# A change to a kernel

A Trainium2 kernel in raw Bass. Each change is traced through the code before it is run; then its result is given, and at the end why.

## The inputs

From the reference program:

~~~python
D_MODEL = 1024
BATCH = 1
SEQ = 256
DEPTH = 1
HEAD_DIM = 64
ROT_DIM = HEAD_DIM // 4
ROPE_THETA = 500000.0
NORM_EPS = 1e-6
NEG_INF = -1e30
BIG = 1e30
A_HEADS = 8
A_BLOCK = 256
A_TOPK = 3
A_QBLOCK = 64
B_HEADS = 8
B_KV_HEADS = 2
B_GROUP = B_HEADS // B_KV_HEADS
CMP_LEN = 32
CMP_STRIDE = 16
CMP_HIDDEN = 256
SLC_BLOCK = 64
SLC_TOPN = 16
WINDOW = 512
B_QBLOCK = 64
PEER_HEADS = 8
PEER_NKEYS = 128
PEER_N = PEER_NKEYS * PEER_NKEYS
PEER_QDIM = 256
PEER_HALF = PEER_QDIM // 2
PEER_TOPK = 16
PEER_CHUNK = 128
A_WIDTH = A_HEADS * HEAD_DIM
B_WIDTH = B_HEADS * HEAD_DIM
B_KV_WIDTH = B_KV_HEADS * HEAD_DIM
N_BRANCH = 2
IN_COLS = 3 * A_WIDTH + B_WIDTH + 6 * B_KV_WIDTH + 3 * B_HEADS + N_BRANCH * D_MODEL
DEPTH_2 = 2
CHUNK = 64
MEM_LEN = 256
SGU_BLOCK = 128
A_GROUPS = 4
A_WIDTH_2 = D_MODEL // 2
A_GROUP_DIM = A_WIDTH_2 // A_GROUPS
POOL_WINDOWS = (2, 4, 8, 16)
B_WIDTH_2 = D_MODEL // 2
B_GROUP_DIM = B_WIDTH_2 // len(POOL_WINDOWS)
C_WIDTH = D_MODEL
CONV_K = 3
def setup_inputs(seed=0):
    out = dict(first_inputs(seed))
    for name, value in second_inputs(seed + 1).items():
        if name != "x":
            out[name + "_2"] = value
    return out
def setup_inputs(seed=0):
    import zlib
    import numpy as np
    out = dict(_drawn_inputs(seed))
    spreads = {}
    factors = {'b_merge': 3.157,
     'a_q_g': 4.745,
     'a_k_g': 4.021,
     'b_q_g': 4.045,
     'b_kc_g': 6.275,
     'b_ks_g': 5.648,
     'b_kw_g': 5.597,
     'cmp_pos_k': 4.902,
     'cmp_k_b1': 8.0,
     'cmp_k_b2': 8.0,
     'cmp_v_b1': 5.91,
     'cmp_v_b2': 3.634,
     'sgu_ln_g_2': 7.22,
     'sgu_ln_b_2': 25.642,
     'sgu_b_2': 3.167,
     'ffn_conv_b_2': 8.0,
     'pool_scale_2': 3.466}
    for name, (base, spread) in spreads.items():
        noise = np.random.default_rng([zlib.crc32(name.encode()), seed]).standard_normal(out[name].shape)
        drawn = base * np.exp(spread * noise) if base else spread * noise
        out[name] = __import__('jax').numpy.asarray(drawn.astype(out[name].dtype))
    for name, factor in factors.items():
        out[name] = (out[name] * factor).astype(out[name].dtype)
    return out
~~~

## The kernel

This version passes the check below. Parts that the changes do not touch are left out, as marked.

~~~python
from contextlib import ExitStack
import numpy as np
import concourse.bass as bass
from concourse import mybir
F32 = mybir.dt.float32
F16 = mybir.dt.float16
U32 = mybir.dt.uint32
ALU = mybir.AluOpType
ACT = mybir.ActivationFunctionType
AXX = mybir.AxisListType.X
P = 128
D = 1024
KT = D // P
T = 256
TT = T // P
# ... lines 16 to 19 left out
SLOT = 2048
RING = 4
HEAD = 64
# ... lines 23 to 31 left out
EXPERT_BLOCKS = 128
HALF_BLOCKS = EXPERT_BLOCKS // 2
SPARSE = 64
DENSE = T - SPARSE
GROUP = 8
GROUPS = DENSE // GROUP
PAIRS_HALF = 64
TOPK = 16
PH = 8
GSCALE = 4096.0
# ... lines 42 to 49 stand in the diff
            ("q1", 4), ("o1", 4), ("ffn1", 33)]
START, SLOTS = {}, 0
for _name, _n in SECTIONS:
    START[_name] = SLOTS
    SLOTS += _n
SMALL = {}
# ... lines 56 to 63 left out
N_SMALL = _at
FIRST = {"w_bgate": (0, KT * 24), "keys": (192, 2 * P), "cmp_w2": (448, 4 * HEAD)}
N_FIRST = 704
# ... lines 67 to 74 left out
STREAM_PART = 64
# ... lines 76 to 78 left out
        self.eng, self.sem, self.n, self.more = eng, sem, 0, 0
# ... lines 80 to 86 left out
def build(nc, streams, small_d, first_d, second_d, mem_d, x_d, u_rows, v_rows, kv_scratch, out_d):
    ctx = ExitStack()
    with ctx:
        def sb(name, shape, dt=F32):
            return ctx.enter_context(nc.sbuf_tensor(name, shape, dt))
        def sem(name):
            return ctx.enter_context(nc.semaphore(name))
# ... lines 94 to 96 left out
        small = sb("small", [P, N_SMALL])
# ... lines 98 to 107 left out
        dots = sb("sparse_dots", [P, 2, PAIRS_HALF])
        H_WORDS = EXPERT_BLOCKS * DENSE
        ARENA = H_WORDS + (6 * D if SPARSE else 0) + KT * T
        arena = sb("arena", [P, ARENA])
        ps = ctx.enter_context(nc.psum_tensor("ps", [P, 8, 512], F32))
# ... lines 113 to 116 left out
        class Area:
            at = 0
            def take(self, n):
                a, self.at = self.at, self.at + n
                assert self.at <= ARENA, self.at
                return arena[:, a:a + n]
        a1 = Area()
        first = a1.take(N_FIRST)
# ... lines 125 to 127 left out
        gb = a1.take(48).rearrange("p (i n) -> p i n", i=TT)
        gT = a1.take(16 * T).rearrange("p (j t) -> p j t", j=16)
        yT = a1.take(8 * T).rearrange("p (j t) -> p j t", j=8)
        mT = a1.take(8 * T).rearrange("p (j t) -> p j t", j=8)
        merge_tmp = a1.take(512)
        xn = a1.take(TT * D).rearrange("p (i n) -> p i n", i=TT)
# ... lines 134 to 143 stand in the diff
        vc2 = a1.take(P)
        kcT = a1.take(P)
        prob = a1.take(2 * 1024).rearrange("p (b k n) -> p b k n", b=2, k=4)
# ... lines 147 to 157 stand in the diff
        cand = a2.take(8 * 256).rearrange("p (h n) -> p h n", h=PH)
        pick = a2.take(2048)
        top_v = a2.take(16 * TOPK).rearrange("p (j k) -> p j k", j=16)
        top_i = a2.take(16 * TOPK).rearrange("p (j k) -> p j k", j=16)
        top_f = a2.take(16 * TOPK).rearrange("p (j k) -> p j k", j=16)
        val = a2.take(PH * TOPK).rearrange("p (h k) -> p h k", h=PH)
        pos_u = a2.take(PH * TOPK).rearrange("p (h k) -> p h k", h=PH)
        digit_u = a2.take(PH * TOPK)
        digit = a2.take(PH * TOPK)
        gate = a2.take(PH * TOPK).rearrange("p (h k) -> p h k", h=PH)
        gate_r = a2.take(2 * PH).rearrange("p (s h) -> p s h", s=2)
# ... lines 169 to 181 stand in the diff
            fetched = a3.take(4 * D).rearrange("p (b n) -> p b n", b=4)
            x_sparse = a3.take(D)
            sparse_sum = a3.take(D)
        xres_T = a3.take(KT * T).rearrange("p (k t) -> p k t", k=KT)
        H = arena[:, 0:H_WORDS].rearrange("p (n t) -> p n t", n=EXPERT_BLOCKS)
# ... lines 187 to 206 left out
        a5.at = mark2
# ... lines 208 to 213 left out
        a6.at = mark2
# ... lines 215 to 219 left out
        a7.at = mark2
# ... lines 221 to 224 left out
        slot_done = sem("slot_done")
# ... lines 226 to 228 left out
        dve_step, act_step, pool_step = sem("dve_step"), sem("act_step"), sem("pool_step")
# ... lines 230 to 232 left out
        x_ready = sem("x_ready")
# ... lines 234 to 246 left out
        gate_shift, gate_exp = sem("gate_shift"), sem("gate_exp")
# ... lines 248 to 253 left out
        x_sparse_psum, x_sparse_ready = sem("x_sparse_psum"), sem("x_sparse_ready")
        pairs_staged, pairs_in = sem("pairs_staged"), sem("pairs_in")
        row_in = [sem(f"row_in_{b}") for b in range(4)]
        dot_ready, dot_gelu, weight_ready = sem("dot_ready"), sem("dot_gelu"), sem("weight_ready")
# ... lines 258 to 262 left out
        y2_by_act, y2_by_dve = sem("y2_by_act"), sem("y2_by_dve")
# ... lines 264 to 269 stand in the diff
        ffn_g_copied, ffn_conv_ready, ffn_gelu, ffn_hid = (
# ... lines 271 to 279 left out
        def _(sp):
            for r in range(RING):
                sp.dma_start(ring[:, r, :], streams[0][r]).then_inc(loaded[r], 16)
            for part, stream in enumerate(streams):
                first_slot = part * STREAM_PART
                begin = RING if part == 0 else 0
                with sp.Fori(begin // RING, stream.shape[0] // RING) as n:
                    for r in range(RING):
                        sp.wait_ge(slot_done, n * RING + (first_slot - RING + r + 1))
                        sp.dma_start(ring[:, r, :], stream[n * RING + r]).then_inc(loaded[r], 16)
        @block.tensor
        def _(pe):
            pos = [0]
            def slot(section=None, k=0, more=0):
                n = pos[0]
                if section is not None:
                    assert n == START[section] + k, (section, k, n)
                pos[0] += 1
                pe.wait_ge(loaded[n % RING], 16 * (n // RING + 1) + more)
                return ring[:, n % RING, :]
            def feature_major(w, bank, act, tiles=(0, 1)):
                for t in tiles:
                    for k in range(KT):
                        ins = pe.matmul(ps[:, bank, t * T:(t + 1) * T],
                                        w[:, k * 2 * P + t * P:k * 2 * P + (t + 1) * P],
                                        act[:, k, :], start=(k == 0), stop=(k == KT - 1))
                return ins
            def token_major(w, bank0, act, k0, kn, first_k, last_k):
                for i in range(TT):
                    for k in range(kn):
                        ins = pe.matmul(ps[:, bank0 + i, :], act[:, k0 + k, i * P:(i + 1) * P],
                                        w[:, k * 512:(k + 1) * 512],
                                        start=(first_k and k == 0), stop=(last_k and k == kn - 1))
                return ins
            def model_out(section, bank0, act, wait=None):
                for s in range(4):
# ... lines 316 to 325 left out
                    ins.then_inc(slot_done, 1)
            def turn(n, src):
                for i in range(TT):
                    if n < 2:
                        pe.wait_ge(xn_ready, 2 * n + i + 1)
                    else:
                        pe.wait_ge(x_ready, 2 * (n - 2) + i + 1)
# ... lines 333 to 341 left out
            for c in range(5):
                if c >= 2:
                    pe.wait_ge(qkv_copied, 2 * (c - 1))
                for kh in range(2):
                    w = slot("proj", 2 * c + kh)
                    token_major(w, 4 + 2 * (c % 2), xT, 4 * kh, 4, kh == 0, kh == 1)\
                        .then_inc(slot_done, 1)
# ... lines 349 to 354 left out
            for s in range(2):
                w = slot("bc", s)
                feature_major(w, 1 + s, xT).then_inc(slot_done, 1)
            def merge_gates(section, s0):
                for s in range(4):
# ... lines 360 to 365 left out
                    feature_major(w, 3 if n % 2 == 0 else 0, xT).then_inc(slot_done, 1)
# ... lines 367 to 379 left out
            for kv in range(2):
                if kv == 1:
                    pe.wait_ge(qkT_ready, 7)
                for q in range(2):
# ... lines 384 to 390 left out
                    ins.then_inc(slot_done, 1)
# ... lines 392 to 402 left out
            def scores(u):
# ... lines 404 to 408 left out
                for r in range(2):
                    rows = slice(HEAD * r, HEAD * (r + 1))
                    bank = 2 * (u % 2) + r
                    if kind == "moba":
                        ins = pe.matmul(ps[:, bank, 0:n], qkT[rows, p, i * P:(i + 1) * P],
                                        qkT[rows, 4 + p, 0:n], start=True, stop=True)
                    else:
                        ins = pe.matmul(ps[:, bank, 0:2 * n].rearrange("q (b n) -> q b n", b=2),
# ... lines 417 to 423 stand in the diff
                kind, p, i = units[u]
# ... lines 425 to 436 left out
            def values(u):
# ... lines 438 to 450 left out
                else:
                    pe.matmul(ps[:, 7, c], vc2, pt[:, 8, :], start=True, stop=False, skip_group_check=True)
                    for r in range(2):
                        for b in range(2):
                            for kt in range(i + 1):
                                v0 = V_B + b * P + r * HEAD
                                ins = pe.matmul(ps[HEAD * r:HEAD * (r + 1), 7, c],
                                                qkv[:, kt, v0:v0 + HEAD],
# ... lines 459 to 467 stand in the diff
                    values(u - 2)
# ... lines 469 to 471 left out
            for s in range(4):
# ... lines 473 to 479 left out
                ins.then_inc(slot_done, 1)
            model_out("w_out", 0, mT, lambda s: pe.wait_ge(merged_ready, 2 * s + 4 if s < 2 else 2 * s + 2))
# ... lines 482 to 499 left out
            for h in range(PH):
                if h >= 2:
                    pe.wait_ge(pq_ready, h - 1)
                w = slot("peer_q", h)
                feature_major(w, 4 + h % 2, xT).then_inc(slot_done, 1)
# ... lines 505 to 528 stand in the diff
                for i in range(TT):
                    c = (k % 2) * T + i * P
                    ins = pe.transpose(ps[:, 4 + k // 2, c:c + P], xres[:, i, k * P:(k + 1) * P], ident)
            ins.then_inc(xres_T_psum, 1)
            base_u, base_v = START["peer_u"], START["peer_v"]
# ... lines 534 to 536 left out
            def up_block(w, o, n, first=False):
# ... lines 538 to 542 left out
                ins.then_inc(slot_done if o % 2 else expert_psum, 1)
            def down_block(w, o, n, last=False):
# ... lines 545 to 549 left out
                if o % 2:
                    ins.then_inc(slot_done, 1)
# ... lines 552 to 768 left out
        def _(act):
            act.dma_start(xres[:], x_d.rearrange("(i p) d -> p i d", p=P)).then_inc(x_in, 16)
            act.dma_start(small[:], small_d).then_inc(small_in, 16)
            act.dma_start(first, first_d).then_inc(first_in, 16)
# ... lines 773 to 778 left out
            for c in range(5):
                act.wait_ge(slot_done, START["proj"] + 2 * c + 2)
# ... lines 781 to 785 left out
            def merge_gates(section, s0):
                for s in range(4):
                    n = s0 + s
                    act.wait_ge(slot_done, START[section] + s + 1)
# ... lines 790 to 800 left out
            for kv in range(2):
                act.wait_ge(slot_done, START["cmp"] + 2 * kv + 2)
                for m in range(2):
                    a = SMALL["cmp_b1"][0] + 2 * kv + m
                    act.activation(hidT[:, kv, m, :], ps[:, (1, 4)[kv] + m, 0:P], ACT.Gelu_apprx_tanh,
                                   bias=small[:, a:a + 1]).then_inc(hid_ready, 1)
            merge_gates("mgate_b", 4)
            act.wait_ge(kcT_psum, 1)
            act.copy(kcT, ps[:, 1, 0:P]).then_inc(kcT_ready, 1)
# ... lines 810 to 824 left out
            def unit_turned(u):
# ... lines 826 to 831 left out
                for a in range(0, k, 4):
                    w = min(4, k - a) * P
                    ins = act.copy(pt[:, a * P:a * P + w], ps[:, 4 + a // 4, 0:w])
# ... lines 835 to 843 stand in the diff
            row_squares(1)
            if SPARSE:
                act.wait_ge(x_sparse_psum, 1)
                for hf in range(2):
                    ins = act.copy(x_sparse[:, hf * 512:(hf + 1) * 512], ps[:, hf, :])
                ins.then_inc(x_sparse_ready, 1)
            for h in range(PH):
# ... lines 851 to 874 stand in the diff
                    .then_inc(xres_T_ready, 1)
            def expert_act(n, b, m):
                if b == 0:
                    act.wait_ge(expert_psum, m + 1)
# ... lines 879 to 891 stand in the diff
            if SPARSE:
                act.wait_ge(dot_ready, PAIRS_HALF)
                act.activation(dots[:, 1, :], dots[:, 0, :], ACT.Gelu_apprx_tanh).then_inc(dot_gelu, 1)
# ... lines 895 to 900 left out
            for c in range(2):
                act.wait_ge(slot_done, START["ab_uv"] + 2 * c + 2)
# ... lines 903 to 905 left out
            for q in range(4):
                act.wait_ge(xt_psum, 8 + q + 1)
                act.copy(xres[:, q // 2, (q % 2) * 512:(q % 2 + 1) * 512], ps[:, q, :]).then_inc(xres_back, 1)
            for q in range(2):
                act.wait_ge(slot_done, START["ab_pool"] + q + 1)
                act.copy(pool_a[:, 2 * q:2 * q + 2, 16:PADT],
                         ps[:, q, :].rearrange("p (g t) -> p g t", g=2)).then_inc(xb_copied, 1)
            for q in range(2):
                act.wait_ge(pool_psum, q + 1)
                for g in range(2 * q, 2 * q + 2):
                    a = SMALL["pool_scale"][0] + g
                    act.activation(y2T[:, 4 + g, :], ps[:, q, (g % 2) * T:(g % 2 + 1) * T], ACT.Copy,
                                   scale=small[:, a:a + 1]).then_inc(y2_by_act, 1)
            def cross(layer):
                n0 = 8 * layer
                for s in range(4):
                    act.wait_ge(slot_done, START[f"q{layer}"] + s + 1)
# ... lines 923 to 932 left out
                def xturned(h):
# ... lines 934 to 936 left out
                    act.copy(xPT[:, h % 2].rearrange("p k t -> p (k t)"), ps[:, 2, :]).then_inc(xPT_ready, 1)
# ... lines 938 to 942 left out
            def feed_forward(layer):
                d0, b0 = FT * layer, START[f"ffn{layer}"]
                cv = SMALL["ffn_conv"][0] + layer * FT * 4
                def gate_copy(j, b, done, free=None):
                    act.wait_ge(slot_done, done)
                    if free is not None:
                        act.wait_ge(ffn_conv_ready, free)
                    act.copy(gpad[:, b, 2:T + 2], ps[:, b, T:2 * T]).then_inc(ffn_g_copied, 1)
                def gate_gelu(j, b, free=None):
# ... lines 952 to 954 left out
                    act.activation(gel[:, b, :], conv[:, b, :], ACT.Gelu_apprx_tanh,
                                   bias=small[:, bass.ds(cv + 3 + j * 4, 1)]).then_inc(ffn_gelu, 1)
# ... lines 957 to 986 left out
        def _(dve):
# ... lines 988 to 1009 left out
            def head_norm(grp):
# ... lines 1011 to 1015 left out
                src = qkv[:, :, c0:c0 + w]
# ... lines 1017 to 1060 left out
            for kv in range(2):
                dve.wait_ge(slot_done, START["bc"] + kv + 1)
                src = ps[:, 1 + kv, :].rearrange("p (g t) -> p g t", g=2)
# ... lines 1064 to 1080 left out
            dve.tensor_reduce(stat[:, 40:41], kcs[:, 1, :], AXX, ALU.add).then_inc(kc_square, 1)
# ... lines 1082 to 1087 left out
            def unit_max(u):
# ... lines 1089 to 1102 left out
                if kind == "nsa":
                    lo = 0
                    cm = SMALL["cmp_mask"][0] + HEAD * i
# ... lines 1106 to 1112 stand in the diff
                dve.tensor_scalar(softm[:, b, 8 + lo:8 + hi], softm[:, b, lo:hi], -QSCALE, None, ALU.mult)\
                    .then_inc(max_ready, 1)
# ... lines 1115 to 1150 left out
            for q in range(2):
                dve.wait_ge(slot_done, START["merge"] + 2 * q + 2)
# ... lines 1153 to 1160 left out
            dve.wait_ge(slot_done, START["w_out"] + 4)
            def add_out(bank0):
                for i in range(TT):
# ... lines 1164 to 1167 left out
                    dve.memset(mark_cell[:], 0.0).then_inc(x_ready, 1)
            add_out(0)
            rms_rows(1)
            for h in range(PH):
                dve.wait_ge(keys_psum, h + 1)
                dve.tensor_copy(sc[:, :, 2 * h:2 * h + 2, :],
                                ps[:, 6 + h % 2, :].rearrange("p (i s n) -> p i s n", i=TT, s=2))\
                    .then_inc(keys_copied, 1)
            dve.wait_ge(keys_copied, PH)
            ti = top_i.bitcast(U32)
            pu = pos_u.bitcast(U32)
            du = digit_u.bitcast(U32)
            for turn_no, i in enumerate(TILES):
                def top16(n, src, vals, idx):
                    for j in range(n):
                        ins = dve.max(vals[:, j, 0:8], src[:, j, :])
                    link(ins)
                    for j in range(n):
                        ins = dve.max_index(idx[:, j, 0:8], vals[:, j, 0:8], src[:, j, :])
                    link(ins)
                    for j in range(n):
                        ins = dve.match_replace(src[:, j, :], vals[:, j, 0:8], src[:, j, :], -3e38)
                    link(ins)
                    for j in range(n):
                        ins = dve.max(vals[:, j, 8:16], src[:, j, :])
                    link(ins)
                    for j in range(n):
                        ins = dve.max_index(idx[:, j, 8:16], vals[:, j, 8:16], src[:, j, :])
                    link(ins)
                top16(16, sc[:, i], top_v, ti)
                dve.tensor_copy(top_f.rearrange("p j k -> p (j k)"), ti.rearrange("p j k -> p (j k)"))
                tv = top_v.rearrange("p (h s) k -> p h s k", s=2)
                c4 = cand.rearrange("p h (a b) -> p h a b", a=TOPK)
                for h in range(PH):
                    ins = dve.tensor_tensor(c4[:, h], tv[:, h, 0, :].unsqueeze(2).to_broadcast([P, TOPK, TOPK]),
                                            tv[:, h, 1, :].unsqueeze(1).to_broadcast([P, TOPK, TOPK]), ALU.add)
                link(ins)
                top16(PH, cand, val, pu)
                dve.tensor_tensor(gate, val, val[:, :, 0:1].to_broadcast([P, PH, TOPK]), ALU.subtract)\
                    .then_inc(gate_shift, 1)
                pf = pu.rearrange("p h k -> p (h k)")
                tf = top_f.rearrange("p (h s) k -> p h s k", s=2)
                iota_a = sm("iota")[:, 0:TOPK]
                for s in range(2):
                    if s == 0:
                        link(dve.tensor_single_scalar(du, pf, 4, ALU.logical_shift_right))
                    else:
                        link(dve.tensor_single_scalar(du, pf, 15, ALU.bitwise_and))
                    link(dve.tensor_copy(digit, du))
                    pk = pick.rearrange("p (h k a) -> p h k a", h=PH, k=TOPK)
                    link(dve.tensor_tensor(pick.rearrange("p (n a) -> p n a", a=TOPK),
                                           digit.unsqueeze(2).to_broadcast([P, P, TOPK]),
                                           iota_a.unsqueeze(1).to_broadcast([P, P, TOPK]), ALU.is_equal))
                    for h in range(PH):
# ... lines 1222 to 1227 left out
                dve.wait_ge(gate_exp, turn_no + 1)
# ... lines 1229 to 1243 left out
                link(dve.tensor_scalar(gf, gf, GSCALE, None, ALU.mult))
                link(dve.tensor_copy(g16, gf))
                link(dve.tensor_copy(routed[:, i, 2, :], g16))
                dve.tensor_tensor(routed[:, i, 3, :], gf, routed[:, i, 2, :], ALU.subtract)\
                    .then_inc(routed_ready, 1)
            def row_dot(m, b, n):
                dve.wait_ge(row_in[b], n * 16 + 16)
                dve.tensor_tensor_reduce(fetched[:, b, :], fetched[:, b, :], x_sparse, 1.0, 0.0, ALU.mult, ALU.add,
                                         dots[:, 0, m:m + 1]).then_inc(dot_ready, 1)
            def row_add(m, b, n, first=False):
                dve.wait_ge(row_in[b], n * 16 + (PAIRS_HALF // 4 + 1) * 16)
                if first:
                    dve.tensor_scalar(sparse_sum, fetched[:, b, :], dots[:, 0, m:m + 1], None, ALU.mult)\
                        .then_inc(row_added, 1)
                else:
                    dve.wait_ge(row_added, m)
                    dve.scalar_tensor_tensor(sparse_sum, fetched[:, b, :], dots[:, 0, bass.ds(m, 1)], sparse_sum,
                                             ALU.mult, ALU.add).then_inc(row_added, 1)
            if SPARSE:
                dve.wait_ge(x_sparse_ready, 1)
                for m in range(PAIRS_HALF // 2):
                    row_dot(m, m % 4, m // 4)
            for n, i in enumerate(TILES):
                dve.wait_ge(routed_psum, n + 1)
                w = min(P, DENSE - i * P)
                dve.tensor_copy(sel16[:, :, i * P:i * P + w],
# ... lines 1270 to 1272 left out
            def one_hots(g, q, b, hf, first=False):
# ... lines 1274 to 1290 left out
            def mixed(m, hf, first=False):
                for g in range(per):
                    one_hots(m * per + g, hf * GROUPS + m * per + g, g % 2, hf, first=(hf == 0 and first and g < 2))
                    if g:
                        apply_gates(m * per + g - 1, hf * GROUPS + m * per + g - 1, (g - 1) % 2, hf)
                    if SPARSE:
                        for b in ((0,), (1, 2), (3,), (0,), (1, 2), (3,))[g]:
                            n = m * 2 + g // 3
                            if hf == 0:
                                row_dot(n * 4 + b + 32, b, n + 8)
                            else:
                                row_add(n * 4 + b, b, n, first=first and g == 0)
                apply_gates(m * per + per - 1, hf * GROUPS + m * per + per - 1, (per - 1) % 2, hf)
            for hf in range(2):
                dve.wait_ge(expert_gelu, HALF_BLOCKS * (hf + 1))
                if hf and SPARSE:
                    dve.wait_ge(pairs_in, 16)
                    dve.wait_ge(dot_gelu, 1)
                    dve.tensor_tensor(dots[:, 0, :], dots[:, 1, :], pairs[:, 1, :], ALU.mult).then_inc(weight_ready, 1)
                    dve.wait_ge(weight_ready, 1)
                mixed(0, hf, first=True)
                if hf == 0 and SPARSE:
                    for m in range(1, 4):
                        mixed(m, hf)
                else:
                    with dve.Fori(1, 4) as m:
                        step.more = (m - 1) * per
                        mixed(m, hf)
                    step.more = 0
                    step.n += per * 2
            if SPARSE:
                with dve.Fori(8, 16) as n:
                    for b in range(4):
                        row_add(n * 4 + b, b, n)
            base = START["ab_uv"]
            dve.wait_ge(peer_psum, 1)
            dve.memset(mark_cell[:], 0.0).then_inc(arena_free, 1)
            for q in range(4):
                dve.tensor_tensor(xT[:, 2 * q:2 * q + 2, :].rearrange("p k t -> p (k t)"),
                                  ps[:, 4 + q, :], xres_T[:, 2 * q:2 * q + 2, :].rearrange("p k t -> p (k t)"),
                                  ALU.add).then_inc(x2_ready, 1)
# ... lines 1332 to 1348 left out
            for i in range(TT):
# ... lines 1350 to 1354 left out
                dve.tensor_tensor(v, v, sgu_ln[:, 1, :], ALU.add).then_inc(uv_ready, 1)
# ... lines 1356 to 1379 left out
            def layer_norm(n, done):
                dve.wait_ge(slot_done, done)
# ... lines 1382 to 1432 left out
            def feed_forward(layer):
# ... lines 1434 to 1445 left out
                def hidden_tile(j, b, h, free=None):
                    dve.wait_ge(ffn_gelu, d0 + j + 1)
                    if free is not None:
                        dve.wait_ge(slot_done, free)
# ... lines 1450 to 1504 left out
        def _(pool):
# ... lines 1506 to 1516 left out
            for grp in range(4):
                n = 16 if grp < 3 else 8
                pool.wait_ge(qk_squares, grp + 1)
# ... lines 1520 to 1536 stand in the diff
                        bass.IndirectOffsetOnAxis(ap=pairs[:, 0, m:m + 1].bitcast(U32), axis=0),
                        bounds_check=EXPERT_BLOCKS * P - 1, oob_is_err=True).then_inc(row_in[b], 16)
                for m in range(PAIRS_HALF):
                    pool.wait_ge(slot_done, START["peer_u"] + m * HALF_BLOCKS // PAIRS_HALF * 7 // 8)
                    if m >= 4:
                        pool.wait_ge(dot_ready, m - 3)
                    fetch(u_rows, m, m % 4)
                for m in range(PAIRS_HALF):
                    pool.wait_ge(slot_done, START["peer_v"] + m * HALF_BLOCKS // PAIRS_HALF * 7 // 8)
                    if m < 4:
                        pool.wait_ge(dot_ready, PAIRS_HALF - 3 + m)
                    else:
                        pool.wait_ge(row_added, m - 3)
# ... lines 1550 to 1556 stand in the diff
            def ln_inverse(k):
                for i in range(TT):
# ... lines 1559 to 1563 left out
            pool.wait_ge(x_ready, 14)
            pool.dma_start(out_d.rearrange("(i p) d -> p i d", p=P), xres[:]).then_inc(out_stored, 16)
            pool.wait_ge(out_stored, 16)
def _slots_feature(w):
    m = w.shape[1] // 256
    return w.reshape(KT, P, m, 256).transpose(2, 1, 0, 3).reshape(m, P, SLOT)
def _slots_token(w):
    m = w.shape[1] // 512
    return w.reshape(2, 4, P, m, 512).transpose(3, 0, 2, 1, 4).reshape(2 * m, P, SLOT)
# ... lines 1573 to 1575 left out
def _stream(a):
    w_in = a["w_in"][0]
    cols, at = {}, 0
# ... lines 1579 to 1583 left out
    proj = np.concatenate([cols["aq"], cols["ak"], bq, cols["bks"], cols["bkw"], cols["av"],
                           cols["bvs"], cols["bvw"]], 1)
    bc = np.concatenate([cols["bkc"].reshape(D, 2, HEAD), cols["bvc"].reshape(D, 2, HEAD)], 1)
    bc = np.repeat(bc.reshape(D, 4, 1, HEAD), 2, 2).reshape(D, 512)
    mg = _slots_feature(cols["mgate"])
    cmp_w = [a[n][0].reshape(2, 8, P, 256).transpose(0, 2, 1, 3).reshape(2, P, SLOT)
# ... lines 1590 to 1593 left out
    merge = np.stack([ups[0][0], ups[1][0], ups[0][1], ups[1][1]])
    u_t = a["peer_u"][0].reshape(EXPERT_BLOCKS, P, KT, P).transpose(0, 3, 2, 1).reshape(EXPERT_BLOCKS, P, D)
    u_t = u_t.reshape(HALF_BLOCKS, 2, P, D).transpose(0, 2, 1, 3).reshape(HALF_BLOCKS, P, SLOT)
    v_r = a["peer_v"][0].reshape(HALF_BLOCKS, 2, P, D).transpose(0, 2, 1, 3).reshape(HALF_BLOCKS, P, SLOT)
    ab = a["ab_w_in_2"][0]
    kvs = []
    for layer in range(2):
        kv = a["xa_wkv_2"][layer]
        kvs += [_slots_feature(kv[:, 0:D]), _slots_token(kv[:, D:])]
    parts = [_slots_token(proj), _slots_feature(bc), mg[0:4], *cmp_w, mg[4:8], merge,
             _slots_rows(a["w_out"][0]), _slots_feature(a["peer_wq"][0]),
             *kvs, u_t, v_r,
             _slots_token(ab[:, 0:1024]), _slots_feature(ab[:, 1024:1536]), _slots_rows(a["ab_w_out_2"][0])]
    for layer in range(2):
        if layer == 1:
            c = a["c_w_in_2"][0].reshape(D, 3, KT, P).transpose(0, 2, 1, 3).reshape(D, 3 * D)
            parts += [_slots_feature(c), _slots_rows(a["c_w_out_2"][0])]
        parts += [_slots_feature(a["xa_wq_2"][layer]),
                  _slots_rows(a["xa_wo_2"][layer])]
        up = a["ffn_w_up_2"][layer].reshape(D, 2, FT, P).transpose(0, 2, 1, 3).reshape(D, 2 * FT * P)
# ... lines 1614 to 1621 left out
def _small(a):
    out = np.zeros((P, N_SMALL), np.float32)
    def put(name, v):
        at, n = SMALL[name]
# ... lines 1626 to 1672 left out
def kernel(**inputs):
# ... lines 1674 to 1678 left out
    parts = [stream[s:s + STREAM_PART] for s in range(0, SLOTS, STREAM_PART)]
# ... lines 1680 to 1688 left out
    kv_scratch = nc.dram_tensor("kv_scratch", (2, P, 2 * KT * T), F32, kind="Internal").ap()
# ... lines 1690 to 1693 left out
~~~

## The check

Each version is built for the chip and then run in the instruction-level simulator with its race detector on. The run must end, and the outputs must be finite and agree with the reference within bounds. A version can fail by a data race, a semaphore race, a deadlock, NaN or inf, wrong values, a read of memory that it has not written, or a refusal by the build. The simulator fills memory that was never written with NaN and refuses most reads of bytes that still belong to an earlier tile.

## Change 1, to the kernel above

~~~diff
--- before.py
+++ after.py
@@ -42,8 +42,8 @@
 FT = 22
 XH = 4
 XSCALE = 256.0 ** -0.5
-SECTIONS = [("proj", 10), ("bc", 2), ("mgate_a", 4), ("cmp", 4), ("mgate_b", 4), ("merge", 4),
-            ("w_out", 4), ("peer_q", 8), ("kv0", 8), ("kv1", 8), ("peer_u", HALF_BLOCKS), ("peer_v", HALF_BLOCKS),
+SECTIONS = [("proj", 10), ("bc", 2), ("mgate_a", 4), ("cmp", 4), ("mgate_b", 4),
+            ("kv0", 8), ("kv1", 8), ("merge", 4), ("w_out", 4), ("peer_q", 8), ("peer_u", HALF_BLOCKS), ("peer_v", HALF_BLOCKS),
             ("ab_uv", 4), ("ab_pool", 2), ("ab_out", 4),
             ("q0", 4), ("o0", 4), ("ffn0", 33),
             ("c_in", 12), ("c_out", 4),
@@ -134,10 +134,12 @@
         mark = a1.at
         qkv = a1.take(TT * PROJ).rearrange("p (i n) -> p i n", i=TT)
         qkT = a1.take(14 * T).rearrange("p (j t) -> p j t", j=14)
+        mark_kv = a1.at
         sq = a1.take(TT * 512).rearrange("p (i n) -> p i n", i=TT)
         rot = a1.take(TT * 8 * ROT)
         XT = a1.take(4 * T).rearrange("p (j t) -> p j t", j=4)
         flat = a1.take(2 * CJ * P).rearrange("p (k j n) -> p k j n", k=2, j=CJ)
+        mark_hid = a1.at
         hidT = a1.take(4 * P).rearrange("p (k m n) -> p k m n", k=2, m=2)
         kcs = a1.take(2 * HEAD).rearrange("p (k n) -> p k n", k=2)
         kc2 = a1.take(P)
@@ -147,11 +149,17 @@
         prob_c = a1.take(2 * P).rearrange("p (b n) -> p b n", b=2)
         PT = a1.take(2 * 1152).rearrange("p (b k n) -> p b k n", b=2, k=9)
         softm = a1.take(2 * 24).rearrange("p (b n) -> p b n", b=2)
+        a_kv = Area()
+        a_kv.at = mark_kv
+        kv_stage = a_kv.take(2 * KT * T)
+        k_stage = kv_stage[:, 0:KT * T].rearrange("p (k t) -> p k t", k=KT)
+        v_stage = kv_stage[:, KT * T:].rearrange("p (i n) -> p i n", i=TT)
+        mem_raw = a_kv.take(KT * T)
+        memT = mem_raw.rearrange("p (k t) -> p k t", k=KT)
+        assert a_kv.at <= mark_hid
         a2 = Area()
         a2.at = N_FIRST
         pqT = a2.take(16 * T).rearrange("p (j t) -> p j t", j=16)
-        mem_raw = a2.take(KT * T)
-        memT = mem_raw.rearrange("p (k t) -> p k t", k=KT)
         assert a2.at <= mark - TT * D
         a2.at = HALF_BLOCKS * DENSE
         sc = a2.take(TT * 16 * P).rearrange("p (i j n) -> p i j n", i=TT, j=16)
@@ -169,13 +177,7 @@
         gate16 = a2.take(PH * TOPK // 2)
         routed = a2.take(TT * 4 * P).rearrange("p (i j n) -> p i j n", i=TT, j=4)
         pairs_out = a2.take(2 * PAIRS_HALF).rearrange("p (s m) -> p s m", s=2)
-        if SPARSE:
-            assert a2.at <= H_WORDS
-            a2.at = H_WORDS
-        kv_stage = a2.take(2 * KT * T)
-        k_stage = kv_stage[:, 0:KT * T].rearrange("p (k t) -> p k t", k=KT)
-        v_stage = kv_stage[:, KT * T:].rearrange("p (i n) -> p i n", i=TT)
-        assert a2.at <= H_WORDS + 4 * D
+        assert a2.at <= H_WORDS
         a3 = Area()
         a3.at = H_WORDS
         if SPARSE:
@@ -264,6 +266,7 @@
         xb_copied, pooled_ready, pool_psum = sem("xb_copied"), sem("pooled_ready"), sem("pool_psum")
         xkv_ready, xq_ready = sem("xkv_ready"), sem("xq_ready")
         mem_in, kv_spilled, kv_in = sem("mem_in"), sem("kv_spilled"), sem("kv_in")
+        v_psum = sem("v_psum")
         xs_psum, xmax_ready, xexp_ready = sem("xs_psum"), sem("xmax_ready"), sem("xexp_ready")
         xprob_ready, xPT_psum, xPT_ready = sem("xprob_ready"), sem("xPT_psum"), sem("xPT_ready")
         xo_psum, xo_ready = sem("xo_psum"), sem("xo_ready")
@@ -417,7 +420,7 @@
                                         qkT[rows, 8 + p, i * P:(i + 1) * P],
                                         qkT[rows, 12:14, 0:n], start=True, stop=True)
                 if kind == "nsa":
-                    ins = pe.matmul(ps[:, 6, 0:P], qkT[:, 8 + p, i * P:(i + 1) * P], kcT,
+                    ins = pe.matmul(ps[:, 7, P:2 * P], qkT[:, 8 + p, i * P:(i + 1) * P], kcT,
                                     start=True, stop=True)
                 ins.then_inc(scores_psum, 1)
             def turn_probs(u):
@@ -459,9 +462,35 @@
                                                 pt[:, (2 * b + r) * (i + 1) + kt, :], start=False,
                                                 stop=(b == 1 and kt == i), skip_group_check=True)
                 ins.then_inc(y_psum, 1)
+            v_slots = {}
+            def memory_chunk(n):
+                layer, c = n // 8, n % 8
+                name = f"kv{layer}"
+                if n:
+                    pe.wait_ge(xkv_ready, n)
+                if c < 4:
+                    w = slot(name, c)
+                    feature_major(w, 6, memT).then_inc(slot_done, 1)
+                    return
+                half, i = (c - 4) // 2, c % 2
+                if i == 0:
+                    for kh in range(2):
+                        v_slots[kh] = slot(name, 4 + 2 * half + kh)
+                for kh in range(2):
+                    for k in range(4):
+                        ins = pe.matmul(ps[:, 6, :], memT[:, 4 * kh + k, i * P:(i + 1) * P],
+                                        v_slots[kh][:, k * 512:(k + 1) * 512],
+                                        start=(kh == 0 and k == 0), stop=(kh == 1 and k == 3))
+                    if i == 1:
+                        ins.then_inc(slot_done, 1)
+                if i == 0:
+                    ins.then_inc(v_psum, 1)
             for u in range(NU + 2):
                 if u < NU:
                     scores(u)
+                    if u == 0:
+                        pe.wait_ge(mem_in, 16)
+                    memory_chunk(u)
                 if 1 <= u <= NU:
                     turn_probs(u - 1)
                 if u >= 2:
@@ -505,24 +534,8 @@
                 if h >= 1:
                     key_scores(h - 1)
             key_scores(PH - 1)
-            def memory_kv(layer):
-                for s in range(4):
-                    if s >= 2:
-                        pe.wait_ge(xkv_ready, 6 * layer + s - 1)
-                    w = slot(f"kv{layer}", s)
-                    feature_major(w, s % 2, memT).then_inc(slot_done, 1)
-                for c in range(2):
-                    for kh in range(2):
-                        w = slot(f"kv{layer}", 4 + 2 * c + kh)
-                        if kh == 0:
-                            pe.wait_ge(xkv_ready, 6 * layer + 3 + c)
-                        token_major(w, 2 * (1 - c), memT, 4 * kh, 4, kh == 0, kh == 1).then_inc(slot_done, 1)
-                pe.wait_ge(xkv_ready, 6 * layer + 6)
-            pe.wait_ge(mem_in, 16)
             if SPARSE:
                 pe.wait_ge(x_sparse_ready, 1)
-            memory_kv(0)
-            memory_kv(1)
             pe.wait_ge(x_ready, 2)
             pe.wait_ge(keys_copied, PH)
             for k in range(KT):
@@ -835,9 +848,27 @@
                 if kind == "nsa":
                     ins = act.copy(pt[:, 8 * P:9 * P], ps[:, 2 * (u % 2), 0:P])
                 ins.then_inc(probT_ready, 1)
+            def memory_copy(n):
+                layer, c = n // 8, n % 8
+                base = START[f"kv{layer}"]
+                half, i = (c - 4) // 2, c % 2
+                if c < 4:
+                    act.wait_ge(slot_done, base + c + 1)
+                elif i == 0:
+                    act.wait_ge(v_psum, 2 * layer + half + 1)
+                else:
+                    act.wait_ge(slot_done, base + 4 + 2 * half + 2)
+                if layer and c in (0, 4):
+                    act.wait_ge(kv_spilled, 16 if c == 0 else 32)
+                if c < 4:
+                    dst = k_stage[:, 2 * c:2 * c + 2, :].rearrange("p k t -> p (k t)")
+                else:
+                    dst = v_stage[:, i, half * 512:(half + 1) * 512]
+                act.copy(dst, ps[:, 6, :]).then_inc(xkv_ready, 1)
             for u in range(NU + 1):
                 if u < NU:
                     unit_exp(u)
+                    memory_copy(u)
                 if u >= 1:
                     unit_turned(u - 1)
             act.wait_ge(x_ready, 2)
@@ -851,24 +882,6 @@
                 act.wait_ge(slot_done, START["peer_q"] + h + 1)
                 act.copy(pqT[:, 2 * h:2 * h + 2, :].rearrange("p j t -> p (j t)"), ps[:, 4 + h % 2, :])\
                     .then_inc(pq_ready, 1)
-            def memory_kv(layer):
-                if layer:
-                    act.wait_ge(kv_spilled, 16)
-                for s in range(4):
-                    act.wait_ge(slot_done, START[f"kv{layer}"] + s + 1)
-                    act.copy(k_stage[:, 2 * s:2 * s + 2, :].rearrange("p k t -> p (k t)"), ps[:, s % 2, :])\
-                        .then_inc(xkv_ready, 1)
-                for c in range(2):
-                    act.wait_ge(slot_done, START[f"kv{layer}"] + 4 + 2 * c + 2)
-                    for i in range(TT):
-                        ins = act.copy(v_stage[:, i, c * 512:(c + 1) * 512], ps[:, 2 * (1 - c) + i, :])
-                    ins.then_inc(xkv_ready, 1)
-            act.wait_ge(mem_in, 16)
-            for i in range(TT):
-                memory_kv(i)
-                act.wait_ge(gate_shift, i + 1)
-                g = gate.rearrange("p h k -> p (h k)")
-                act.activation(g, g, ACT.Exp).then_inc(gate_exp, 1)
             act.wait_ge(xres_T_psum, 1)
             for q in range(4):
                 act.copy(xres_T[:, 2 * q:2 * q + 2, :].rearrange("p k t -> p (k t)"), ps[:, 4 + q, :])\
@@ -879,13 +892,21 @@
                 else:
                     act.wait_ge(slot_done, m + (START["peer_u"] + 1))
                 act.activation(H[:, n, :], ps[:, b, 0:DENSE], ACT.Gelu_apprx_tanh).then_inc(expert_gelu, 1)
-            with act.Fori(0, HALF_BLOCKS // 2) as n:
+            g = gate.rearrange("p h k -> p (h k)")
+            at = 0
+            for i, stop in enumerate((9, 20)):
+                with act.Fori(at, stop) as n:
+                    for b in range(2):
+                        expert_act(n * 2 + b, b, n)
+                at = stop
+                act.wait_ge(gate_shift, i + 1)
+                act.activation(g, g, ACT.Exp).then_inc(gate_exp, 1)
+            with act.Fori(at, HALF_BLOCKS // 2) as n:
                 for b in range(2):
                     expert_act(n * 2 + b, b, n)
             act.wait_ge(sel_ready, 2)
             if SPARSE:
                 act.wait_ge(pairs_in, 16)
-            act.wait_ge(kv_spilled, 32)
             with act.Fori(HALF_BLOCKS // 2, EXPERT_BLOCKS // 2) as n:
                 for b in range(2):
                     expert_act(n * 2 + b, b, n)
@@ -1106,7 +1127,7 @@
                     for r in range(2):
                         c = HEAD * r
                         dve.tensor_tensor_reduce(prob_c[:, b, HEAD * r:HEAD * (r + 1)],
-                                                 ps[:, 6, c:c + HEAD], small[:, cm:cm + HEAD], 1.0, -3e38,
+                                                 ps[:, 7, P + c:P + c + HEAD], small[:, cm:cm + HEAD], 1.0, -3e38,
                                                  ALU.add, ALU.max, softm[:, b, r:r + 1])
                 hi = 2 + 2 * nb
                 step.link(dve.memset(mark_cell[:], 0.0))
@@ -1520,17 +1541,21 @@
                 inv_root(stat[:, 24:24 + n], stat[:, 8:8 + n], n, 1.0 / HEAD, NORM_EPS).then_inc(qk_rstd, 1)
             pool.wait_ge(kc_square, 1)
             inv_root(stat[:, 41:42], stat[:, 40:41], 1, 1.0 / HEAD, NORM_EPS).then_inc(kc_rstd, 1)
+            pool.wait_ge(slot_done, START["cmp"] + 4)
+            pool.dma_start(mem_raw, mem_d).then_inc(mem_in, 16)
+            HALF_KV = KT * T
+            for n in range(4):
+                pool.wait_ge(xkv_ready, 4 * (n + 1))
+                if n:
+                    pool.wait_ge(kv_spilled, 16 * n)
+                part = slice(HALF_KV * (n % 2), HALF_KV * (n % 2 + 1))
+                pool.dma_start(kv_scratch[n // 2][:, part], kv_stage[:, part]).then_inc(kv_spilled, 16)
             row_inverse(1)
-            pool.wait_ge(x_ready, 2)
-            pool.dma_start(mem_raw, mem_d).then_inc(mem_in, 16)
-            for layer in range(2):
-                pool.wait_ge(xkv_ready, 6 * (layer + 1))
-                pool.dma_start(kv_scratch[layer], kv_stage).then_inc(kv_spilled, 16)
             if SPARSE:
                 pool.wait_ge(pairs_staged, 2)
                 pool.dma_start(pairs[0:SPARSE], pairs_out[SPARSE:P]).then_inc(pairs_in, 16)
                 pool.wait_ge(pairs_in, 16)
-                pool.wait_ge(kv_spilled, 32)
+                pool.wait_ge(kv_spilled, 64)
                 def fetch(table, m, b):
                     pool.indirect_dma_start(
                         fetched[:, b, :], None, table,
@@ -1550,7 +1575,7 @@
                     fetch(v_rows, m, m % 4)
             pool.wait_ge(arena_free, 1)
             pool.dma_start(second[:, 0:N_SECOND_EARLY], second_d[:, 0:N_SECOND_EARLY]).then_inc(second_early_in, 16)
-            pool.wait_ge(kv_spilled, 32)
+            pool.wait_ge(kv_spilled, 64)
             pool.dma_start(kv_all.rearrange("p (l n) -> p l n", l=2), kv_scratch.rearrange("l p n -> p l n"))\
                 .then_inc(kv_in, 16)
             pool.dma_start(second[:, N_SECOND_EARLY:], second_d[:, N_SECOND_EARLY:]).then_inc(second_ln_in, 16)
~~~

### Trace

1. The diff, in order.
 - `SECTIONS`: `kv0` and `kv1` move from after `peer_q` to before `merge`, so the `START` values change.
 - Area a1: `mark_kv`, `mark_hid`; new area `a_kv` holds `kv_stage` (4096 words) and `mem_raw` (2048 words).
 - Area a2 loses `mem_raw` and `kv_stage`.
 - New semaphore `v_psum`.
 - Compressed scores move from bank 6, columns 0:P, to bank 7, columns P:2P, on PE and in the DVE read.
 - PE: `memory_chunk(u)` joins the attention loop and writes bank 6; the old `memory_kv` goes.
 - ACT: `memory_copy(u)` joins; the old `memory_kv` goes; the gate Exp moves into the expert loop at trips 9 and 20; a `kv_spilled` wait goes.
 - Pool: `mem_in` load, then four half spills of 16 increments each; the later waits become 64.

2. Slot numbers. The prefix is `proj` 10, `bc` 2, `mgate_a` 4, `cmp` 4, `mgate_b` 4, which is 24 slots. After the change `kv0` starts at 24, `kv1` at 32, `merge` at 40, `w_out` at 44, `peer_q` at 48 and `peer_u` at 56. Before, `merge` was 24, `w_out` 28, `peer_q` 32, `kv0` 40, `kv1` 48 and `peer_u` 56. Only the 32 slots 24 to 55 are permuted, and totals are unchanged.

3. PE consumption order. The loop calls `slot("kv0", 0)` when `pos[0]` is 24, and the assertion `n == START[section] + k` holds. Chunks 0 to 3 take slots 24 to 27. Chunk 4 takes slots 28 and 29, chunk 6 takes 30 and 31. Layer 1 takes 32 to 39. This assertion compares two counters inside the builder; it does not inspect the weights that occupy the slot.

4. Are the ring counts sound for the held V slots? At chunk 4, slots 28 and 29 are both waited for. Neither is released until chunk 5, where each `kh` has `ins.then_inc(slot_done, 1)`. Two held slots fit in `RING = 4`, and slot 29 was refilled after slot 25 was released by chunk 1. The loader can proceed; this closes. ACT waits `base + 4 + 2 * half + 2`, that is 30 for the first half, exactly the count after chunk 5. For chunk 4 it waits `v_psum` 1, incremented on the last matmul of that chunk.

5. Is bank 6 reused safely? `memory_chunk(n)` waits `xkv_ready` at least n, and each `memory_copy` increments it once. Chunk 1 waits 1, chunk 8 waits 8, chunk 15 waits 15. PE therefore writes bank 6 only after ACT has emptied it. Single-bank use is ordered by those lines.

6. Does the staging handshake match? Pool spills part 0 after `xkv_ready` 4, part 1 after 8, part 0 again after 12, part 1 after 16, with `kv_spilled` reaching 16, 32, 48, 64. ACT waits 16 before overwriting K for layer 1 and 32 before overwriting V. Pool waits on the prior spill before issuing each next one, so 16 and 32 are full counts for completed transfers, as the Trainium skill's DMA page requires. Fetches and the final `kv_all` load wait 64. Closed.

7. Could the staging placement break? `sq` is 1024 words, `rot` 256, `XT` 1024, and `flat` must supply at least 3840 for the assertion; `CJ` is left out. `mem_raw` falls in `flat`, and Pool waits `START["cmp"] + 4`, after the final compressed matmuls. `kcs` and `hidT` lie above `mark_hid`. Last uses of `sq` and `rot` are in left-out lines, so nothing is claimed about them.

8. Could the moved Exp deadlock? ACT processes 9 pairs, 18 blocks, then waits `gate_shift` 1. PE's first-half up blocks need `xT`, slots and ACT's GELU, while DVE's top-k needs `keys_copied` and no expert result in the printed lines. DVE waits `gate_exp` 1 only after incrementing `gate_shift`. The second pause is at 20 pairs, below the 32 pairs of the first half. No printed cycle appears. Blocks 0 to 39 lie below `HALF_BLOCKS * DENSE`, where `sc` begins.

9. Bank 7 now carries both `values` output `ps[:, 7, c]` and compressed scores at P:2P. Can `scores(u)` meet the reader of the unit u-3 output? PE issues it directly after `values(u - 3)`. The scores wait lines 404 to 408, the definition of `c` and the output reader are left out. The Trainium skill's PSUM page says that engines on one bank and quadrant collide even at different addresses, so an order is needed; whether a hidden wait supplies it cannot be decided from the print. It stays a possible race.

10. Who fills slots 24 to 55 in DRAM? `_stream` builds `parts = [_slots_token(proj), _slots_feature(bc), mg[0:4], *cmp_w, mg[4:8], merge,` then `_slots_rows(a["w_out"][0]), _slots_feature(a["peer_wq"][0]),` then `*kvs, u_t, v_r,`. No hunk alters that list. Its order is `merge` at 24 to 27, `w_out` at 28 to 31, `peer_wq` at 32 to 39, the memory weights at 40 to 55. The Sync queue loads `stream[n * RING + r]` sequentially and knows no section name.

11. Consequence by example. `memory_chunk(0)` multiplies `memT` with slot 24, which is the first `merge` weight. Chunk 4 uses slots 28 and 29, `w_out` rows. Layer 1 is projected by `peer_wq`. In the other direction the `merge` section reads slots 40 to 43, memory K weights of layer 0; `w_out` reads its V weights; `peer_q` reads layer 1's weights. All are finite [128, 2048] blocks, so no shape check or uninitialised read exposes the exchange. The branch merge, the residual update, PEER routing and both cross attentions all take wrong matrices.

12. Does a later printed line restore the order? The `kvs` loop builds its entries in layer order, and `parts` continues by concatenation; the closing lines 1614 to 1621 are left out, but the list carries no section names to sort by, and the passing `SECTIONS` matched this literal order directly. The permutation therefore stands.

13. Weighing: the bank 7 sharing is a possible race that hinges on hidden waits. The stream mismatch occurs on every schedule and yields finite but wrong results. The forecast is a value mismatch, with a race on bank 7 as the main alternative.

Verdict before the run: it gives wrong values (chance of passing: 4 in 100).

### Result

The version failed with a data race.

~~~text
RaceCondition: Single-core race (core 0)
WRITE(arena) without proper synchronization with prior op READ(arena) that updates kv_spilled to 64, but this WRITE only waited on kv_spilled >= 48. The prior op is SDMA packets on SWDGE queue 0 (qPoolDynamic) engines 0,1,2,3,4,5,6,7,8,9,10,11,12,13,14,15 (#4 on engine 0).
Prior Instruction I-8513 :  PL DMACopy wait:S[kv_spilled]>=48 out=[dt.float32@kv_scratch_set+526336:[[4096, 128], [1, 2048]]] in=[dt.float32@arena_set+22256:[[32768, 128], [1, 2048]]] queue=qPoolDynamic mode=Copy oob_is_err=True cce_op=AluOpType.bypass single_packet=False ant_dge_precooked=False  update:S[kv_spilled]+=16
Current Instruction I-6499 : DVE TensorReduce wait:S[dve_step]>=106 out=[dt.float32@arena_set+22480:[[32768, 128], [1, 128]]] in=[dt.float32@arena_set+18432:[[32768, 128], [16, 128], [1, 16]]] op=AluOpType.add axis=AxisListType.X  update:S[dve_step]++1
~~~

## Trying a fix

The message names Pool's fourth spill, which waited for 48 and raises `kv_spilled` to 64. It reads 2048 words from 22256, the V half of `kv_stage`. DVE's reduction reads `pick` at 18432 and writes 22480. Counting area a2 from 12288 puts `routed` at 21968, so 22480 is `routed[:, 1, 0, :]`. The new `a_kv` placement set this off; the old stage stood at `H_WORDS`. No printed DVE line waits for 64. One wait before the routing loop protects `pick`, the tables, `routed` and `pairs_out`, and precedes ACT's upper H writes through `sel_ready`. Separately, steps 10 to 12 hold: the race stopped the run before values were compared, and `parts` must follow `SECTIONS`, with `*kvs` before `merge`.

~~~diff
--- before.py
+++ after.py
@@ -1196,4 +1196,5 @@
                     .then_inc(keys_copied, 1)
             dve.wait_ge(keys_copied, PH)
+            dve.wait_ge(kv_spilled, 64)
             ti = top_i.bitcast(U32)
             pu = pos_u.bitcast(U32)
@@ -1626,7 +1627,7 @@
         kv = a["xa_wkv_2"][layer]
         kvs += [_slots_feature(kv[:, 0:D]), _slots_token(kv[:, D:])]
-    parts = [_slots_token(proj), _slots_feature(bc), mg[0:4], *cmp_w, mg[4:8], merge,
-             _slots_rows(a["w_out"][0]), _slots_feature(a["peer_wq"][0]),
-             *kvs, u_t, v_r,
+    parts = [_slots_token(proj), _slots_feature(bc), mg[0:4], *cmp_w, mg[4:8],
+             *kvs, merge, _slots_rows(a["w_out"][0]), _slots_feature(a["peer_wq"][0]),
+             u_t, v_r,
              _slots_token(ab[:, 0:1024]), _slots_feature(ab[:, 1024:1536]), _slots_rows(a["ab_w_out_2"][0])]
     for layer in range(2):
~~~

At 64 all four spills have completed, so routing may overwrite both staging halves. The spills need only chunks from the attention loop, so the DVE wait adds no visible cycle. The stream keeps its length and places the memory weights at 24 to 55 as `SECTIONS` asks: kv at 24 to 39, the others at 40 to 55. What remains is a later race or deadlock around the moved gate Exp, whose PE counterpart is left out. Chance of passing: 80 in 100.

The patched version passed the check.

The run confirms both edits together; neither was run alone, and the patched version was not run on a chip. The patch cures the race and keeps the change. It gives up overlap of the last spill with the first top-k, which needs no V-half words. The forecast's "places the memory weights at 24 to 55" is false: they take 24 to 39. That `sel_ready` orders ACT's H writes rests on left-out lines.

## Why change 1 failed

The deciding rule is the Trainium skill's DMA page: only the full completion count shows a transfer finished. Before the change, separate words protected `routed`, so no count was needed. A chip has the same unordered overlap and could spill routing values as V; whether its timing ever does so is not run.

The second fault's rule is that `parts` and `SECTIONS` must list one order, because slots carry no names.

The trace in hindsight. Step 7 asked only who used the staging words before the change's new writes. It said "Last uses of `sq` and `rot` are in left-out lines" and never laid `kv_stage` against a2, whose buffers are written afterwards. Step 6 closed on ACT, the fetches and `kv_all`, without asking which later writers lack the wait for 64. Step 8 placed `sc` for the expert blocks but did not carry the sum on to `routed`.

The removed lines `a2.at = H_WORDS` and `kv_stage = a2.take(2 * KT * T)` showed that separation was being given up. With 2560 projection columns from the ten `proj` slots, the printed `take` calls put `mark_kv` at word 20208, if the left-out lines 125 to 127 take no arena words. That sum could be made before the run. A DVE wait for 64 could not hide in unchanged lines either, since `kv_spilled` used to end at 32. Step 13 therefore named only bank 7 as a possible race and missed the one in the arena.

Steps 10 to 12 found a real second fault, the stale stream order, which the race kept from showing. The bank 7 sharing left open in step 9 is untouched by the patched version, which passed the simulator.

To carry over. When a DMA staging buffer moves into a shared arena, compute its word range against every area that aliases it, including later users. For each overlapping writer, find what orders it after the completion of the last DMA that reads those words, such as a wait for that DMA's completion count, the writer's own or one that it inherits through another engine; an order after merely that DMA's issue is not enough.
